# A change to a kernel

A Trainium2 kernel in raw Bass. Each change is traced through the code before it is run; then its result is given, and at the end why.

## The inputs

From the reference program:

~~~python
D_MODEL = 1024
BATCH = 1
SEQ = 256
DEPTH = 1
DEC_BATCH = 8
DEC_SEQ = 1
PAST_LEN = 1024
PAGE_SIZE = 128
SSM_EXPAND = 2
D_INNER = SSM_EXPAND * D_MODEL
SSM_HEAD_DIM = 64
SSM_HEADS = D_INNER // SSM_HEAD_DIM
SSM_GROUPS = 4
SSM_HEADS_PER_GROUP = SSM_HEADS // SSM_GROUPS
D_STATE = 128
CONV_WIDTH = 4
CONV_DIM = D_INNER + 2 * SSM_GROUPS * D_STATE
SSD_CHUNK = 128
ATTN_HEAD_DIM = 64
HEADS_PER_DIL_GROUP = 4
DIL_GROUPS = ((128, 1), (512, 4), (2048, 16))
N_ATTN_HEADS = HEADS_PER_DIL_GROUP * len(DIL_GROUPS)
ATTN_WIDTH = N_ATTN_HEADS * ATTN_HEAD_DIM
ATTN_OUT_WIDTH = HEADS_PER_DIL_GROUP * ATTN_HEAD_DIM
PROJ_SIZES = (D_INNER, CONV_DIM, SSM_HEADS, ATTN_WIDTH, ATTN_WIDTH, ATTN_WIDTH, D_MODEL, D_MODEL)
D_IN_PROJ = D_INNER + CONV_DIM + SSM_HEADS + 3 * ATTN_WIDTH + 2 * D_MODEL
N_EXPERTS = 32
TOP_K = 4
D_FF = D_MODEL
SWIGLU_LIMIT = 7.0
SWIGLU_ALPHA = 1.702
MOE_BLOCK = 128
ALPHA = (2.0 * DEPTH) ** 0.25
BETA = (8.0 * DEPTH) ** -0.25
~~~

The reference program's inputs, by name, type and shape:

~~~text
x_prompt: float32 [1, 256, 1024]
x_sample: float32 [8, 1, 1024]
state_ssm: float32 [1, 8, 32, 64, 128]
state_conv: float32 [1, 8, 3, 3072]
cache_kv_w128: float32 [1, 8, 128, 2, 4, 64]
cache_kv_w512: float32 [1, 8, 512, 2, 4, 64]
cache_kv_w2048: float32 [1, 8, 2048, 2, 4, 64]
w_in: float32 [1, 1024, 9504]
conv_w: float32 [1, 4, 3072]
conv_b: float32 [1, 3072]
dt_bias: float32 [1, 32]
a_log: float32 [1, 32]
d_skip: float32 [1, 32]
ssm_norm_g: float32 [1, 2048]
w_out_ssm: float32 [1, 2048, 1024]
w_out_attn: float32 [1, 256, 1024]
w_out: float32 [1, 1024, 1024]
ln1_g: float32 [1, 1024]
ln1_b: float32 [1, 1024]
w_router: float32 [1, 1024, 32]
b_router: float32 [1, 32]
w_gate_up: float32 [1, 32, 1024, 2048]
b_gate_up: float32 [1, 32, 2048]
w_down: float32 [1, 32, 1024, 1024]
b_down: float32 [1, 32, 1024]
ln2_g: float32 [1, 1024]
ln2_b: float32 [1, 1024]
~~~

## The kernel

This version passes the check below. Parts that the changes do not touch are left out, as marked.

~~~python
from contextlib import ExitStack
import numpy as np
import concourse.bass as bass
from concourse import mybir
F32 = mybir.dt.float32
F32R = mybir.dt.float32r
I32 = mybir.dt.int32
U32 = mybir.dt.uint32
ALU = mybir.AluOpType
ACT = mybir.ActivationFunctionType
X = mybir.AxisListType.X
P = 128
D = 1024
KT = D // P
TP, TS = 256, 8
T = TP + TS
INNER, HEADS, HP, NST, GROUPS = 2048, 32, 64, 128, 4
# ... lines 18 to 20 left out
ZT, XT, QT, GT = 16, 24, 18, 16
# ... lines 22 to 34 left out
NE, TOPK, FF = 32, 4, 1024
LIMIT, SW_ALPHA = 7.0, 1.702
BLK = 64
# ... lines 38 to 43 left out
N_SSM, N_ATT, N_OUT = 8, 1, 4
HSN = 2
GU_CH, DN_CH = 4, 2
SLOTS = 6
PAIR = GU_CH + DN_CH
NQ, QW = 4, 32
def bc(ap, shape):
    return ap.broadcast_to(shape)
def build(nc, x_prompt, x_sample, state_ssm, state_conv, cache_kv_w128, cache_kv_w512, cache_kv_w2048, w_in,
# ... lines 53 to 61 left out
    def S(name):
        if name not in sems:
            sems[name] = keep.enter_context(nc.semaphore(name))
        return sems[name]
# ... lines 66 to 68 left out
        def then(self, ins):
            self.n = self.n + 1
            ins.then_inc(self.sem, 1)
            self.eng.wait_ge(self.sem, self.n)
    with keep:
        def sb(stack, name, shape, dt=F32):
            return stack.enter_context(nc.sbuf_tensor(name, shape, dt))
        psum = keep.enter_context(nc.psum_tensor("psum", [P, 8, 512], F32))
        bank = [psum[:, i, :] for i in range(8)]
# ... lines 78 to 87 left out
        def stage(name):
            return S(next(s for s, names in STAGES.items() if name in names))
        def reached(name):
            s, names = next((s, names) for s, names in STAGES.items() if name in names)
            return S(s), names.index(name) + 1
        ident = sb(keep, "ident", [P, P])
        ones = sb(keep, "ones", [P, P])
        later = sb(keep, "later", [P, P])
        iota64 = sb(keep, "iota64", [P, BLK])
# ... lines 97 to 117 left out
        SM, XB = 0, 912
        QK = XB + XT * T
        ZA = QK + QT * T
        SA = ZA + ZT * T
# ... lines 122 to 132 left out
        qkv = place(QK, "qkv", [P, QT, T])
        zz = place(ZA, "zz", [P, ZT, T])
        gates = place(SA, "gates", [P, GT, T])
        xh = place(XX, "xh", [P, KT, T], F32R)
        xl = place(XX + KT * T, "xl", [P, KT, T], F32R)
        stsum = place(QK + 3936, "stsum", [P, XT, TS])
        stprod = place(QK + 4128, "stprod", [P, XT, TS, CW - 1])
        x_tok = place(ZA, "x_tok", [P, 3, D])
        wdt = place(QK + 1024, "wdt", [P, KT, HEADS])
        wdt_h = place(QK + 1280, "wdt_h", [P, KT, HEADS], F32R)
        wdt_l = place(QK + 1536, "wdt_l", [P, KT, HEADS], F32R)
        tail = place(QK, "tail", [11, XT, P])
        cs = place(QK + 12 * T, "cs", [P, XT, 32])
# ... lines 146 to 167 left out
        rstd = place(HA + 6208, "rstd", [P, GROUPS, T])
# ... lines 169 to 179 left out
        qk = place(QK, "qk", [P, 2, 3, 256])
        pj = place(QK + 1536, "pj", [P, TS, 3, QW])
        sown = place(QK + 2304, "sown", [P, 2, 256])
        own_head = place(QK + 2816, "own_head", [P, NQ])
        own_token = place(QK + 2824, "own_token", [P, NQ])
# ... lines 185 to 195 left out
        wmh = place(HA, "wmh", [P, 4, CH])
        wmx = place(XX, "wmx", [P, 2, CH])
        moe = ExitStack()
# ... lines 199 to 209 stand in the diff
        gate = sb(moe, "gate", [P, 3, TOPK])
        gsum = sb(moe, "gsum", [P, 3])
        pick = sb(moe, "pick", [P, 3, TOPK, NE])
        pick2 = sb(moe, "pick2", [P, 3, TOPK, NE])
        mask = sb(moe, "mask", [P, 3, NE])
        gm = sb(moe, "gm", [P, 3, NE])
        gmT = sb(moe, "gmT", [NE, T])
        strict = sb(moe, "strict", [P, P])
# ... lines 218 to 220 left out
        spare64 = sb(moe, "spare64", [P, NE])
        first64 = sb(moe, "first64", [P, NE])
        fold = sb(moe, "fold", [P, NE])
        lpart = sb(moe, "lpart", [P, T])
# ... lines 225 to 230 stand in the diff
        tab = sb(moe, "tab", [1, MAX_BLK + 5], I32)
        lnst = sb(moe, "lnst", [P, 3, 16])
        oneh = sb(moe, "oneh", [P, 3, BLK])
        ohg = sb(moe, "ohg", [P, 3, 2, BLK])
# ... lines 235 to 238 left out
        gsam = sb(moe, "gsam", [P, BLK])
# ... lines 240 to 245 left out
        ysamp = sb(moe, "ysamp", [TS, D])
        yjunk = sb(moe, "yjunk", [TS, D])
        sums = sb(moe, "sums", [TS, 8])
        x1T = [xres[:, t, 0:KT * r].rearrange("p (k i) -> p k i", k=KT) for t, r in ((0, P), (1, P), (2, TS))]
        part_cols = (slice(0, P), slice(P + TS, T), slice(P, P + TS))
# ... lines 251 to 282 left out
        def moe_slot(m):
            at = m % SLOTS
            two = (whm[:, 0:2, :], wmh[:, 0:2, :], wmh[:, 2:4, :], wmx[:, :, :], wnat[:, 0:2, :], wnat[:, 2:4, :])[at]
# ... lines 286 to 294 left out
        def _(sp):
# ... lines 296 to 363 left out
            def native(i):
                if i < RING:
                    sp.wait_ge(S("tile_done"), 2 * (N_PROJ - RING + i) + 2)
                else:
                    sp.wait_ge(S("native_used"), i - RING + 1)
                dst = wnat[:, native_slot(i), :]
                if i < N_SSM:
                    pair, half = divmod(i, 2)
# ... lines 372 to 409 left out
            for m in range(10):
                if m == 4:
# ... lines 412 to 414 left out
                    sp.wait_ge(S("native_used"), N_SSM + 1)
                elif m == 5:
                    sp.wait_ge(S("native_used"), N_SSM + 3)
# ... lines 418 to 421 left out
                elif m < 8:
# ... lines 423 to 451 left out
            for t in range(2):
                for half in range(2):
                    cols = slice(512 * half, 512 * half + 512)
                    sp.wait_ge(S("y_ready"), 2 * t + half + 1)
                    sp.dma_start(y_prompt[0, t * P:(t + 1) * P, cols], x1[:, t, cols]).then_inc(S("y_out"), 16)
            sp.wait_ge(S("y_out"), 64)
        @block.gpsimd
        def _(pool):
            own = Chain(pool, "pool_chain")
            g = nc.gpsimd
            g.memset(ones[:, :], 1.0).then_inc(stage("ones_ready"), 1)
            g.memset(step64[:, :], float(BLK)).then_inc(S("pool_z"), 1)
# ... lines 464 to 468 left out
            with nc.allow_non_contiguous_dma(reason="32 words"):
# ... lines 470 to 473 left out
            g.affine_select(out=later[:, :], in_=later[:, :], compare_op=ALU.is_ge, fill=0.0, base=0,
                            pattern=[[1, P]], channel_multiplier=-1).then_inc(S("consts_ready"), 1)
            g.iota(iota64[:, :], [[1, BLK]], base=1, channel_multiplier=0,
                   allow_small_or_imprecise_dtypes=True).then_inc(S("consts_ready"), 1)
            def c_tile(gi):
                pool.wait_ge(S("cexp_done"), gi + 1)
                ct = xbc[:, C0 + gi, P:2 * P].unsqueeze(1)
                g.tensor_tensor(ctile[:, :, :], ctile[:, :, :], bc(ct, [P, HPG, P]), ALU.mult).then_inc(
                    S("ctile_ready"), 1)
            for gi in range(GROUPS):
                c_tile(gi)
            for gi in range(GROUPS):
# ... lines 486 to 489 left out
            pool.wait_ge(S("yz_ready"), GROUPS + 1)
            for blk, base in enumerate((0, P, 0)):
                g.iota(reli[:, blk * P:(blk + 1) * P], [[-1, P]], base=base,
                       channel_multiplier=1).then_inc(S("rel_ready"), 1)
            pool.wait_ge(S("pssm_out"), 16 * GROUPS)
            g.iota(sback[:, :], [[-1, P]], base=P, channel_multiplier=0,
                   allow_small_or_imprecise_dtypes=True).then_inc(S("rel_ready"), 1)
# ... lines 497 to 502 stand in the diff
                    h = gi * HG + hg
                    g.tensor_scalar(pa[:, h, P:3 * P], pa[:, h, P:3 * P], ast[:, 7, 1, h:h + 1], None,
                                    ALU.mult).then_inc(S("pa_ready"), 1)
            for gi, (w, _) in enumerate(DIL):
                if w > TP:
                    dst = prompt_kv[gi][0, 0, 0:w - TP].rearrange("(p a) t h e -> p a (t h e)", p=P)
                    g.dma_start(dst, bc(zero[:, :].unsqueeze(1), [P, (w - TP) // P, 512])).then_inc(
                        S("zeros_out"), 16)
            pool.wait_ge(S("native_used"), N_SSM)
            g.memset(blkbase[:, :], 0.0).then_inc(S("pool_z"), 1)
            g.tensor_tensor(strict[:, :], later[:, :], ident[:, :], ALU.subtract).then_inc(S("ecol_ready"), 1)
            for dst, pattern, base in ((ecol[:, :], [[1, NE]], 0), (spare64[:, :], [[-BLK, NE]], BLK * (NE - 1)),
                                       (first64[:, :], [[BLK, NE]], 1),
                                       (limits[:, :, :].rearrange("p m e -> p (m e)"), [[BLK, TOPK], [0, NE]], BLK)):
                g.iota(dst, pattern, base=base, channel_multiplier=0,
                       allow_small_or_imprecise_dtypes=True).then_inc(S("ecol_ready"), 1)
            for n in range(MAX_OV):
                last = g.memset(ovc[0:1, n, :], float(n))
            last.then_inc(S("ecol_ready"), 1)
            g.iota(tabf[0:1, 0:MAX_BLK + 5], [[1, MAX_BLK + 5]], base=0, channel_multiplier=0,
                   allow_small_or_imprecise_dtypes=True).then_inc(S("ecol_ready"), 1)
# ... lines 524 to 526 left out
            def row_in_block(n, e):
                g.tensor_tensor(sl[:, :], slot[:, :, bass.ds(e, 1)].rearrange("p t e -> p (t e)"),
                                bc(blkbase[:, 0:1], [P, 3]), ALU.subtract).then_inc(S("sl_ready"), 1)
# ... lines 530 to 537 left out
            pool.wait_ge(*reached("slot_ready"))
# ... lines 539 to 544 left out
            with pool.Fori(1, nblk) as b:
# ... lines 546 to 550 left out
                pool.wait_ge(S("oneh_ready"), b + 1)
                row_in_block(b + 1, e2)
            rows_ = x1[0:TS, 2, :]
# ... lines 554 to 557 left out
            own.then(g.tensor_tensor(rows_, rows_, lnp[0:TS, 0, :], ALU.mult))
            g.tensor_tensor(rows_, rows_, lnp[0:TS, 1, :], ALU.add).then_inc(stage("ysamp_done"), 1)
# ... lines 560 to 562 left out
        def _(act):
# ... lines 564 to 601 left out
            def slot(m):
# ... lines 603 to 617 left out
                else:
                    a.activation(gates[:, m - G_AT, :], out, ACT.Sigmoid).then_inc(S("bank_free"), 1)
# ... lines 620 to 625 left out
            def tails_out(half):
                act.wait_ge(S("tail_psum"), 6 * half + 6)
# ... lines 628 to 635 left out
            for u in range(XT // 2):
                slot(2 * u)
                slot(2 * u + 1)
                if u == 0:
# ... lines 640 to 643 left out
                    a.activation(hcol[:, 2:3], hcol[:, 1:2], ACT.Exp).then_inc(S("dt_ln"), 1)
                if u == 1:
                    act.wait_ge(*reached("acum_ready"))
                    a.activation(dts[:, 4, 0:TP], dts[:, 4, 0:TP], ACT.Exp, scale=-1.0).then_inc(S("dt_exp"), 1)
                    a.activation(hcol[:, 4:5], acum[:, 1, P - 1:P], ACT.Exp).then_inc(S("dt_exp"), 1)
                    a.activation(dts[:, 7, 8:16], dts[:, 3, TP:T], ACT.Exp).then_inc(S("dt_exp"), 1)
# ... lines 650 to 671 left out
            def ssd_prepare(it):
# ... lines 673 to 679 left out
                if c == 1:
                    if gi:
                        act.wait_ge(S("ssd_y"), it - 1)
                    a.activation(ctile[:, :, :], lm, ACT.Exp).then_inc(S("cexp_done"), 1)
# ... lines 684 to 688 left out
                a.activation(lm, lm, ACT.Exp, scale=-1.0).then_inc(S("lexp_done"), 1)
# ... lines 690 to 719 left out
            act.wait_ge(S("ssd_y"), 2 * GROUPS)
            act.wait_ge(S("ssd_state"), 2 * GROUPS)
# ... lines 722 to 741 left out
            for gi in range(GROUPS):
                act.wait_ge(S("var_ready"), gi + 1)
                a.activation(rstd[:, gi, :], rstd[:, gi, :], ACT.Sqrt).then_inc(S("std_done"), 1)
            slot(68)
            slot(69)
            act.wait_ge(S("yz_ready"), GROUPS + 1)
# ... lines 748 to 751 left out
            slot(70)
            slot(71)
            act.wait_ge(*reached("qkvs_psum"))
            act.wait_ge(S("pssm_out"), 16 * GROUPS)
# ... lines 756 to 759 left out
            slot(72)
            slot(73)
# ... lines 762 to 781 left out
            for h in range(NH):
                act.wait_ge(S("amax_ready"), h + 1)
                a.activation(pa[:, h, 0:P], pa[:, h, 0:P], ACT.Exp, bias=ast[:, 1, 0, h:h + 1],
                             accum_out=ast[:, 2, 0, h:h + 1])
                a.activation(pa[:, h, P:3 * P], pa[:, h, P:3 * P], ACT.Exp, bias=ast[:, 1, 1, h:h + 1],
# ... lines 787 to 790 left out
            a.activation(ast[:, 5, :, :], ast[:, 5, :, :], ACT.Exp).then_inc(stage("aw_done"), 1)
# ... lines 792 to 810 left out
            a.activation(ss[:, :, :], ss[:, :, :], ACT.Exp).then_inc(stage("sexp_done"), 1)
# ... lines 812 to 814 left out
            a.activation(sst[:, 5, :], sst[:, 5, :], ACT.Exp).then_inc(stage("sw_done"), 1)
            act.wait_ge(*reached("pj_psum"))
            act.wait_ge(*reached("pj_clear"))
            for gi, (_, d) in enumerate(DIL):
# ... lines 819 to 821 left out
                             ACT.Copy).then_inc(S("pj_ready"), 1)
            act.wait_ge(S("oT_ready"), 3)
            act.wait_ge(S("kv_out"), 16 * 12)
            act.dma_start(xres[:, 0:2, :], x_prompt[0].rearrange("(t p) d -> p t d", p=P)).then_inc(S("xres_in"), 16)
# ... lines 826 to 833 stand in the diff
                act.wait_ge(S("var_ready"), GROUPS + nth + 1)
                a.activation(lnst[0:r, t, 14:15], lnst[0:r, t, 14:15], ACT.Sqrt).then_inc(S("std_done"), 1)
            deviation(2, 0)
            deviation(0, 1)
            act.wait_ge(S("x1T_psum"), 1)
            a.activation(x1T[2][:, :, :], bank[5][:, 0:KT * TS].rearrange("p (k i) -> p k i", k=KT), ACT.Copy).then_inc(
                S("x1T_ready"), 1)
            act.wait_ge(S("x1T_psum"), 2)
            a.activation(x1T[0][:, :, :], psum[:, 6:8, :].rearrange("p b (k i) -> p (b k) i", i=P), ACT.Copy).then_inc(
                S("x1T_ready"), 1)
            act.wait_ge(*reached("lpart0_psum"))
            a.activation(lpart[:, 0:P + TS], bank[4][:, 0:P + TS], ACT.Copy).then_inc(S("lpart_ready"), 1)
            deviation(1, 2)
            for half in range(2):
                act.wait_ge(S("x1T_psum"), 3 + half)
                a.activation(x1T[1][:, 4 * half:4 * half + 4, :], bank[half].rearrange("p (k i) -> p k i", i=P),
# ... lines 850 to 859 stand in the diff
            nblk = act.value_load(tab[0:1, MAX_BLK + 3:MAX_BLK + 4], min_val=NE, max_val=MAX_BLK)
            def sigmoid(b):
                act.wait_ge(S("gate_in"), b + 1)
# ... lines 863 to 867 left out
            def gate_rows(b):
                act.wait_ge(S("gt_done"), b + 1)
                a.activation(gtok[:, :], bank[2][:, 0:TP], ACT.Copy)
                a.activation(gsam[0:BLK, 0:TS], bank[2][0:BLK, TP:T], ACT.Copy)
                a.activation(gsam[BLK:P, QW:QW + TS], bank[2][BLK:P, TP:T], ACT.Copy).then_inc(S("gt_ready"), 1)
# ... lines 873 to 880 left out
            rows_, s = x1[0:TS, 2, :], sums
            a.activation(yjunk[:, :], rows_, ACT.Copy, scale=ALPHA).then_inc(S("ysamp_ready"), 1)
            act.wait_ge(S("sums_done"), 1)
            for half in range(2):
                a.activation(ysamp[:, 512 * half:512 * half + 512], bank[7][QW * half:QW * half + TS, :],
# ... lines 886 to 889 left out
            own.then(a.activation(s[:, 1:2], s[:, 0:1], ACT.Copy, scale=-1.0 / D))
            own.then(a.activation(yjunk[:, :], rows_, ACT.Square, bias=s[:, 1:2], accum_out=s[:, 3:4]))
            own.then(a.activation(s[:, 3:4], s[:, 3:4], ACT.Copy, scale=1.0 / D, bias=EPS))
# ... lines 893 to 901 left out
        def _(dve):
            v = nc.vector
            own = Chain(dve, "dve_chain")
            for k in range(KT):
                dve.wait_ge(S("xh_done"), k + 1)
                v.tensor_tensor(xl[:, k, :], bank[(k + 4) % 8][:, 0:T], xh[:, k, :].bitcast(F32), ALU.subtract).then_inc(
                    S("xl_done"), 1)
            def low(m):
# ... lines 910 to 912 left out
                v.tensor_tensor(half_of(wlow, m), half_of(wraw, m), high_of(m).bitcast(F32), ALU.subtract).then_inc(
# ... lines 914 to 917 left out
            v.tensor_tensor(wdt_l[:, :, :], wdt[:, :, :], wdt_h[:, :, :].bitcast(F32), ALU.subtract).then_inc(
# ... lines 919 to 930 left out
            own.then(v.tensor_tensor(stprod[:, :, :, :], cs[:, :, 5:29].rearrange("p f (b j) -> p f b j", j=CW - 1),
                                     bc(cs[:, :, 0:CW - 1].unsqueeze(2), [P, XT, TS, CW - 1]), ALU.mult))
# ... lines 933 to 947 left out
            v.tensor_copy(head4[:, :, :], bc(ident[0:HEADS, 0:HEADS].unsqueeze(2), [HEADS, HEADS, 4])).then_inc(
# ... lines 949 to 976 left out
            xs_ = xbc[:, X0:X0 + ZT, TP:T]
# ... lines 978 to 993 left out
            def ssd_scores(it):
# ... lines 995 to 997 left out
                v.tensor_tensor(lm, lm, bc(cbm[:, it % 2, :].unsqueeze(1), [P, HPG, P]), ALU.mult).then_inc(
                    S("scores_ready"), 1)
            def ssd_finish(it):
                gi, c = divmod(it, 2)
                cols = slice(c * P, (c + 1) * P)
# ... lines 1003 to 1059 left out
            dve.wait_ge(S("y_done"), 2 * GROUPS)
            dve.wait_ge(S("bank_free"), Q_AT)
            for i in range(ZT // 2):
                if i == 4:
                    dve.wait_ge(S("ysc_in"), 16)
                    v.tensor_tensor(xs_, ysf[:, :, :], xskip[:, :, :], ALU.add).then_inc(stage("ys_done"), 1)
                    dve.wait_ge(*reached("ys_done"))
                    v.tensor_tensor(zz[:, :, TP:T], zz[:, :, TP:T], xs_, ALU.mult).then_inc(S("yz_ready"), 1)
# ... lines 1068 to 1079 left out
            for gi in range(GROUPS):
                dve.wait_ge(S("std_done"), gi + 1)
# ... lines 1082 to 1135 left out
            def gated_a(pair):
                dve.wait_ge(S("native_used"), 2 * pair + 2)
# ... lines 1138 to 1145 left out
            def query_times_keys(b):
# ... lines 1147 to 1149 left out
                at = 2 * (b % 2)
# ... lines 1151 to 1153 left out
                v.tensor_tensor(pr[:, 0:2, :], keys01[:, :, b, :], bank[at].rearrange("p (g c) -> p g c", g=2), ALU.mult)
                v.tensor_tensor(pr[0:keys[2], 2, :], keys2[0:keys[2], b, :], bank[at + 1][0:keys[2], 0:256],
# ... lines 1156 to 1170 left out
            for gi, (w, d) in enumerate(DIL):
# ... lines 1172 to 1183 left out
            for gi in range(3):
                n = keys[gi]
                part = ss[:, gi * HG:(gi + 1) * HG, 0:n]
                at = bank[4][QW:QW + TS, 0:256] if gi == 2 else bank[4 + gi][0:TS, :]
                last = v.scalar_tensor_tensor(out=part, in0=at.rearrange("b (h j) -> b h j", j=n), scalar=SCALE, in1=part,
# ... lines 1189 to 1191 left out
            v.tensor_tensor(ss[:, :, :], ss[:, :, :], bc(sst[:, 0, :].unsqueeze(2), [TS, NH, P + 1]),
                            ALU.subtract).then_inc(stage("sarg_ready"), 1)
# ... lines 1194 to 1200 left out
            own.then(v.tensor_tensor(ss[:, :, :], ss[:, :, :], bc(sst[:, 7, :].unsqueeze(2), [TS, NH, P + 1]), ALU.mult))
            v.tensor_copy(sst[:, 1, :], sst[:, 7, :]).then_inc(stage("sp_ready"), 1)
            own.then(v.tensor_tensor(selfo[:, :].rearrange("b (h e) -> b h e", e=DH),
                                     vs.rearrange("b (h e) -> b h e", e=DH),
                                     bc(ss[:, :, P:P + 1], [TS, NH, DH]), ALU.mult))
# ... lines 1206 to 1212 left out
            v.tensor_tensor(sown[:, :, :].rearrange("p r (h e) -> p r h e", e=DH),
                            bank[5].rearrange("p (r h e) -> p r h e", r=2, e=DH),
                            bc(own_head[:, :].unsqueeze(1).unsqueeze(3), [P, 2, HG, DH]), ALU.mult).then_inc(
                S("sown_ready"), 1)
            dve.wait_ge(*reached("so_psum"))
            v.tensor_copy(oT[:, :, TP:T], bank[4][:, 0:2 * TS].rearrange("p (f b) -> p f b", b=TS)).then_inc(
                S("oT_ready"), 1)
# ... lines 1220 to 1225 stand in the diff
                ga = gates[:, 2 * pair:2 * pair + 2, :]
                v.tensor_tensor(ga, ga, gb, ALU.add).then_inc(S("merge_done"), 1)
            def statistics(t, nth):
                r = P if t < 2 else TS
                st = lnst[0:r, t, :]
                own.then(v.bn_aggr(st[:, 12:14], st[:, 0:12]))
                v.tensor_scalar(st[:, 14:15], st[:, 13:14], EPS, None, ALU.add).then_inc(S("var_ready"), 1)
            def scaled_rows(t, nth, done):
                r = P if t < 2 else TS
                st = lnst[0:r, t, :]
                for half in range(2):
                    cols = slice(512 * half, 512 * half + 512)
                    xs_ = x1[0:r, t, cols]
                    v.scalar_tensor_tensor(out=xs_, in0=xs_, scalar=st[:, 12:13], in1=lnp[0:r, 0, cols],
                                           op0=ALU.subtract, op1=ALU.mult)
                dve.wait_ge(S("std_done"), GROUPS + nth + 1)
                own.then(v.reciprocal(st[:, 14:15], st[:, 14:15]))
                for half in range(2):
                    cols = slice(512 * half, 512 * half + 512)
                    xs_ = x1[0:r, t, cols]
                    v.scalar_tensor_tensor(out=xs_, in0=xs_, scalar=st[:, 14:15], in1=lnp[0:r, 1, cols],
                                           op0=ALU.mult, op1=ALU.add).then_inc(S(done), 1)
            for z in (x1[:, 2, :], lg[:], ixf[:], gate[:], pick[:], mask[:]):
                last = v.memset(z, 0.0)
            own.then(last)
            v.memset(mx[:], 0.0)
            v.memset(cnt[:, 3, :], 1.0)
# ... lines 1253 to 1260 stand in the diff
                        cols = slice(256 * q, 256 * q + 256)
                        last = v.scalar_tensor_tensor(out=x1[0:r, t, cols], in0=xres[0:r, t, cols], scalar=ALPHA,
                                                      in1=bank[4][QW * q:QW * q + TS, 0:256], op0=ALU.mult, op1=ALU.add)
                    own.then(last)
                for half in range(2):
                    cols = slice(512 * half, 512 * half + 512)
# ... lines 1267 to 1282 stand in the diff
                own.then(v.tensor_tensor(pick[0:r, t, :, :], bc(ecol[0:r, :].unsqueeze(1), [r, TOPK, NE]),
                                         bc(ixf[0:r, t, 0:TOPK].unsqueeze(2), [r, TOPK, NE]), ALU.is_equal))
# ... lines 1285 to 1301 stand in the diff
            own.then(v.tensor_tensor(delta, incl, over_, ALU.subtract))
            own.then(v.scalar_tensor_tensor(out=delta, in0=delta, scalar=float(BLK), in1=spare64[:, :], op0=ALU.mult,
                                            op1=ALU.add))
            own.then(v.scalar_tensor_tensor(out=slot[:, :, :], in0=rank, scalar=float(BLK), in1=each_tile(delta),
                                            op0=ALU.is_ge, op1=ALU.mult))
# ... lines 1307 to 1316 stand in the diff
            own.then(v.tensor_tensor(gate[:, :, :], gate[:, :, :], bc(gsum[:, :].unsqueeze(2), [P, 3, TOPK]), ALU.mult))
            own.then(v.tensor_tensor(pick2[:, :, :, :].rearrange("p t j e -> p (t j) e"),
                                     pick[:, :, :, :].rearrange("p t j e -> p (t j) e"),
                                     bc(gate[:, :, :].rearrange("p t j -> p (t j)").unsqueeze(2), [P, 3 * TOPK, NE]),
# ... lines 1321 to 1326 left out
            own.then(v.tensor_tensor(ovc[:, :, :], ovc[:, :, :], bc(incl[0:1, :].unsqueeze(1), [1, MAX_OV, NE]),
# ... lines 1328 to 1337 left out
            def one_hot(n):
                dve.wait_ge(S("sl_ready"), n + 1)
                dve.wait_ge(S("ohg_ready"), n)
                v.tensor_tensor(oneh[:, :, :], bc(iota64[:, :].unsqueeze(1), [P, 3, BLK]),
                                bc(sl[:, :].unsqueeze(2), [P, 3, BLK]), ALU.is_equal).then_inc(S("oneh_ready"), 1)
            def gated(b):
                dve.wait_ge(S("oneh_ready"), b + 1)
                dve.wait_ge(S("gcol_ready"), b + 1)
                v.tensor_tensor(ohg[:, :, :, :], bc(oneh[:, :, :].unsqueeze(2), [P, 3, 2, BLK]),
                                bc(gcol[:, :].unsqueeze(2).unsqueeze(3), [P, 3, 2, BLK]), ALU.mult).then_inc(
                    S("ohg_ready"), 1)
            def hidden(b):
# ... lines 1350 to 1354 left out
                v.tensor_tensor(hb[:, :].rearrange("p (h f r) -> p h f r", h=2, r=QW),
                                hturn[:, :].rearrange("p (h f r) -> p h f r", h=2, r=QW),
                                bc(bcur[:, :].unsqueeze(1).unsqueeze(3), [P, 2, 2 * KT, QW]), ALU.add).then_inc(
# ... lines 1358 to 1386 left out
            for t in range(2):
                dve.wait_ge(S("sums_done"), 2 + t)
                for half in range(2):
                    cols = slice(512 * half, 512 * half + 512)
                    own.then(v.scalar_tensor_tensor(out=x1[:, t, cols], in0=x1[:, t, cols], scalar=ALPHA,
                                                    in1=bank[3 + 2 * t + half], op0=ALU.mult, op1=ALU.add))
                    last = v.bn_stats(lnst[:, t, 6 * half:6 * half + 6], x1[:, t, cols])
                own.then(last)
                if t == 1:
                    dve.wait_ge(*reached("ystd_ready"))
                    v.reciprocal(sums[:, 5:6], sums[:, 4:5]).then_inc(stage("yrstd_ready"), 1)
# ... lines 1398 to 1400 left out
        def _(pe):
# ... lines 1402 to 1443 left out
            def conv_tails(u):
# ... lines 1445 to 1449 left out
                for f in (2 * u, 2 * u + 1):
                    at = bank[3 + f // 4] if f < 12 else bank[f // 4 - 3]
# ... lines 1452 to 1477 left out
            mm(bank[2][:, 0:HEADS], ones[0:HEADS, :], dts[:, 6, 0:HEADS], start=True, stop=True).then_inc(stage("dt_psum"), 1)
# ... lines 1479 to 1482 left out
            def ssd_prepare(it):
                gi, c = divmod(it, 2)
                cols = slice(c * P, (c + 1) * P)
# ... lines 1486 to 1488 left out
                else:
                    pe.wait_ge(S("consts_ready"), 2)
# ... lines 1491 to 1495 left out
                mm(bank[1][:, P:2 * P], xbc[:, B0 + gi, cols], xbc[:, C0 + gi, cols], start=True, stop=True).then_inc(
# ... lines 1497 to 1527 left out
            def bc_spread(b):
# ... lines 1529 to 1532 left out
                for gi in range(GROUPS):
                    rows_ = slice(QW * gi, QW * gi + QW)
                    one = QW * gi + QW - TS + b
# ... lines 1536 to 1556 left out
            def square_sums(gi):
                pe.wait_ge(S("ysq_sum"), gi + 1)
                mm(bank[gi][:, 0:T], ones[:, :], ysq[:, gi % 2, 0, :], start=True, stop=True).then_inc(S("ss_psum"), 1)
# ... lines 1560 to 1567 left out
            pe.wait_ge(S("var_ready"), GROUPS)
            pe.wait_ge(S("hout_ready"), GROUPS)
# ... lines 1570 to 1589 left out
            def from_ssm(n):
                pair, r = divmod(n, 4)
# ... lines 1592 to 1595 left out
                if r == 0 and pair:
                    pe.wait_ge(S("a_read"), pair)
# ... lines 1598 to 1604 left out
                if r % 2:
                    last.then_inc(S("native_used"), 1)
# ... lines 1607 to 1618 left out
            def weights_times_v(m):
                hg, gi = divmod(m, 3)
                pe.wait_ge(S("pT_ready"), m + 1)
                rows_ = slice(DH * (hg % 2), DH * (hg % 2) + DH)
                cols = slice((hg // 2) * P, (hg // 2) * P + P)
                vcol = slice((hg % 2) * DH, (hg % 2) * DH + DH)
                vt = kvtok[:, :, 6 + 2 * gi + hg // 2, vcol]
                mm(bank[2][rows_, cols], vt[:, 0, :], pT[:, m % 2, 0:P], start=(gi == 0), stop=(gi == 2))
                mm(bank[3][rows_, cols], vt[:, 0, :], pT[:, m % 2, P:2 * P], start=(gi == 0), stop=False)
                mm(bank[3][rows_, cols], vt[:, 1, :], pT[:, m % 2, 2 * P:3 * P], start=False,
                   stop=(gi == 2)).then_inc(S("pv_done"), 1)
            def query_spread(b):
                if b >= 2:
                    pe.wait_ge(S("qk_made"), b - 1)
                one = bc(ident[0:TS, b:b + 1], [TS, P])
                q = qkvs[:, 0:6, :].rearrange("b f c -> b (f c)")
                at = 2 * (b % 2)
                mm(bank[at], one, q[:, 0:512], start=True, stop=True)
                mm(bank[at + 1][:, 0:256], one, q[:, 512:768], start=True, stop=True).then_inc(S("q_psum"), 1)
# ... lines 1638 to 1652 left out
            for n in range(NH + 1):
                if n == 4:
                    pe.wait_ge(S("qk_done"), TS)
                    pe.wait_ge(S("score_read"), NH)
                    for h in range(NH):
                        gi, hg = divmod(h, HG)
                        k = keys[gi]
                        at = bank[4][QW:QW + TS, hg * k:hg * k + k] if gi == 2 else bank[4 + gi][0:TS, hg * k:hg * k + k]
                        last = (mm if gi == 2 else tr)(at, stok[0:k, h, :], ident[0:k, 0:k])
# ... lines 1662 to 1691 left out
                    last = mm(bank[4][:, TS * f + NQ * r:TS * f + NQ * r + NQ], sown[:, r, f * P:(f + 1) * P],
                              own_token[:, :], start=False, stop=(r == 1))
            last.then_inc(stage("so_psum"), 1)
            def native_rows(i):
# ... lines 1696 to 1701 stand in the diff
                if m == 6:
                    pe.wait_ge(S("a_read"), 4)
                for a_ in range(2):
                    last = mm(bank[m][:, 0:T], w[:, a_, m * P:(m + 1) * P], oT[:, a_, :], start=(a_ == 0),
                              stop=(a_ == 1))
# ... lines 1707 to 1709 left out
            w = [native_rows(N_SSM + N_ATT + j) for j in range(N_OUT)]
            for k in range(KT):
                for q in range(NQ):
                    last = mm(bank[4][QW * q:QW * q + TS, 0:256], gates[:, k, TP:T], w[k // 2][:, k % 2, 256 * q:256 * q + 256],
                              start=(k == 0), stop=(k == KT - 1))
            last.then_inc(S("mix_psum"), 1)
            def turn_rows(t, ks):
                r = P if t < 2 else TS
                for k in ks:
                    at = (bank[6 + k // 4][:, (k % 4) * P:(k % 4 + 1) * P], bank[k // 4][:, (k % 4) * P:(k % 4 + 1) * P],
# ... lines 1720 to 1740 stand in the diff
                for q in range(NQ):
                    last = mm(at[QW * q:QW * q + QW, cols], wr[:, 4 * i + q, :], x1T[t][:, 4 * i + q, :], start=(i == 0),
                              stop=(i == 1))
                return last
            def logits_sum(t):
                at = (bank[5][:, P:P + NE], bank[3][:, 0:NE], bank[5][0:TS, P + NE:P + 2 * NE])[t]
# ... lines 1747 to 1761 stand in the diff
            for i in range(2):
                pe.wait_ge(S("x1T_ready"), 3 + i)
                last = logits_part(1, i)
# ... lines 1765 to 1784 stand in the diff
                        mm(bank[3 + 2 * t + half], gmT[:, t * P:(t + 1) * P], bdn[:, 512 * half:512 * half + 512],
                           start=True, stop=False)
                mm(bank[7][0:BLK, :], zero[:, 0:BLK], zero[:, :], start=True, stop=False)
                for half in range(2):
                    mm(bank[7][QW * half:QW * half + TS, :], gmT[:, TP:T], bdn[:, 512 * half:512 * half + 512],
                       start=False, stop=False)
            def gather(n):
                pe.wait_ge(S("oneh_ready"), n + 1)
                for h in range(2):
                    for t in range(3):
                        for q in range(NQ):
                            src = x1[:, t, :].rearrange("p (j q i a) -> p q j a i", q=NQ, i=QW, a=2)[:, q, :, :, :]
                            last = mm(bank[0][q * QW:(q + 1) * QW, 256 * h:256 * h + 256], oneh[:, t, h * QW:(h + 1) * QW],
                                      src, start=(t == 0), stop=(t == 2))
                last.then_inc(S("gath_done"), 1)
            def gate_up(b, m0, rep):
                pe.wait_ge(S("xst_ready"), b + 1)
                for j in range(GU_CH):
                    moe_landed(pe, m0 + j, rep)
                    w = moe_slot(m0 + j).rearrange("p (a u j q c) -> p a q u j c", a=2, u=2, j=2, q=NQ)
                    for a_ in range(2):
                        k = 2 * j + a_
                        for h in range(2):
                            for q in range(NQ):
                                last = mm(bank[h][q * QW:(q + 1) * QW, :], xst[:, h, k, :], w[:, a_, q, :, :, :],
                                          start=(k == 0), stop=(k == KT - 1))
                    last.then_inc(S("chunk_used"), 1)
            def down(b, m0, rep, final=False):
                pe.wait_ge(S("hst_ready"), b + 1)
                pe.wait_ge(S("gt_ready"), b + 1)
                for j in range(DN_CH):
# ... lines 1816 to 1819 left out
                    for c in range(4):
# ... lines 1821 to 1823 left out
                        for half in range(2):
                            col = c * D + 512 * half
                            last = mm(bank[2][BLK * half:BLK * half + BLK, :], hst[:, k, :, :].rearrange("p h r -> p (h r)"),
# ... lines 1827 to 1833 left out
            def combine(b, final):
                pe.wait_ge(S("orow_ready"), b + 1)
                if final:
                    mm(bank[7][0:BLK, :], gsam[:, :], orow[:, :], start=False, stop=True).then_inc(S("sums_done"), 1)
                for t in range(2):
                    for half in range(2):
                        rows_ = slice(BLK * half, BLK * half + BLK)
                        last = mm(bank[3 + 2 * t + half], gtok[rows_, t * P:(t + 1) * P], orow[rows_, :], start=False,
                                  stop=final)
                    if final:
# ... lines 1844 to 1849 stand in the diff
                r = P if t < 2 else TS
                last = tr(bank[3][0:NE, t * P:t * P + r], gm[0:r, t, :], ident[0:r, 0:r])
            last.then_inc(stage("gmT_psum"), 1)
            gate_up(0, 0, 0)
# ... lines 1854 to 1868 left out
_INS = ["x_prompt", "x_sample", "state_ssm", "state_conv", "cache_kv_w128", "cache_kv_w512", "cache_kv_w2048", "w_in",
        "conv_w", "conv_b", "dt_bias", "a_log", "d_skip", "ssm_norm_g", "w_out_ssm", "w_out_attn", "w_out", "ln1_g",
        "ln1_b", "w_router", "b_router", "w_gate_up", "b_gate_up", "w_down", "b_down", "ln2_g", "ln2_b"]
_KV = [w for w, _ in DIL]
_OUTS = ([(1, TP, D), (TS, 1, D), (1, 1, HEADS, HP, NST), (1, 1, CW - 1, CONV_DIM)]
# ... lines 1874 to 1876 left out
def kernel(**inputs):
# ... lines 1878 to 1885 left out
    for i, shape in enumerate(_OUTS):
# ... lines 1887 to 1890 left out
~~~

## The check

Each version is built for the chip and then run in the instruction-level simulator with its race detector on. The run must end, and the outputs must be finite and agree with the reference within bounds. A version can fail by a data race, a semaphore race, a deadlock, NaN or inf, wrong values, a read of memory that it has not written, or a refusal by the build. The simulator fills memory that was never written with NaN and refuses most reads of bytes that still belong to an earlier tile.

## Change 1, to the kernel above

~~~diff
--- before.py
+++ after.py
@@ -199,11 +199,13 @@
         xres = sb(moe, "xres", [P, 3, D])
         lnp = sb(moe, "lnp", [P, 2, D])
         bdn = sb(moe, "bdn", [NE, D])
+        sb(moe, "moe_gap", [P, QK - 6144])
+        x1 = sb(moe, "x1", [P, 3, D])
+        lg = sb(moe, "lg", [P, 3, NE])
         wr = sb(moe, "wr", [P, KT, NE])
         br = sb(moe, "br", [P, NE])
-        sb(moe, "moe_gap", [P, QK - 6432])
-        x1 = sb(moe, "x1", [P, 3, D])
-        lg = sb(moe, "lg", [P, 3, NE])
+        lncol = sb(moe, "lncol", [P, KT])
+        bw = sb(moe, "bw", [P, NE])
         mx = sb(moe, "mx", [P, 3, 8])
         ix = sb(moe, "ix", [P, 3, 8], U32)
         ixf = sb(moe, "ixf", [P, 3, 8])
@@ -225,6 +227,7 @@
         cnt = sb(moe, "cnt", [P, 4, NE])
         slot = sb(moe, "slot", [P, 3, NE])
         sl = sb(moe, "sl", [P, 3])
+        sl0 = sb(moe, "sl0", [P, 3])
         blkbase = sb(moe, "blkbase", [P, 1])
         ovc = sb(moe, "ovc", [1, MAX_OV, NE])
         tabf = sb(moe, "tabf", [1, MAX_BLK + 5])
@@ -497,6 +500,10 @@
             pool.wait_ge(S("scores_psum"), NH)
             pool.wait_ge(S("qkvs_ready"), 2)
             g.memset(pj[:, :, :, :], 0.0).then_inc(stage("pj_clear"), 1)
+            with nc.allow_non_contiguous_dma(reason="one column per partition"):
+                g.dma_start(wr[:, :, :], w_router[0].rearrange("(k p) e -> p k e", p=P)).then_inc(S("router_w"), 16)
+                g.dma_start(br[:, :], b_router.broadcast_to([P, NE])).then_inc(S("router_w"), 16)
+                g.dma_start(lncol[:, :], ln1_b[0].rearrange("(k p) -> p k", p=P)).then_inc(S("router_w"), 16)
             pool.wait_ge(*reached("coef_ready"))
             for hg in range(HG):
                 for gi in range(3):
@@ -826,8 +833,6 @@
             act.dma_start(xres[0:TS, 2, :], x_sample.rearrange("b s d -> (b s) d")).then_inc(S("xres_in"), 16)
             act.dma_start(lnp[:, 0, :], ln1_g.broadcast_to([P, D])).then_inc(S("xres_in"), 16)
             act.dma_start(lnp[:, 1, :], ln1_b.broadcast_to([P, D])).then_inc(S("xres_in"), 16)
-            act.dma_start(wr[:, :, :], w_router[0].rearrange("(k p) e -> p k e", p=P)).then_inc(S("router_in"), 16)
-            act.dma_start(br[:, :], b_router.broadcast_to([P, NE])).then_inc(S("router_in"), 16)
             act.dma_start(bdn[:, :], b_down[0]).then_inc(S("router_in"), 16)
             def deviation(t, nth):
                 r = P if t < 2 else TS
@@ -850,10 +855,11 @@
                              ACT.Copy).then_inc(S("x1T_ready"), 1)
             act.wait_ge(*reached("lpart1_psum"))
             a.activation(lpart[:, P + TS:T], bank[2][:, 0:P], ACT.Copy).then_inc(S("lpart_ready"), 1)
+            act.wait_ge(*reached("gdiff_ready"))
+            a.activation(gate[:, :, :], gate[:, :, :], ACT.Exp).then_inc(stage("gexp_done"), 1)
+            act.wait_ge(S("x1_done"), 6)
             act.dma_start(lnp[:, 0, :], ln2_g.broadcast_to([P, D])).then_inc(S("ln2_in"), 16)
             act.dma_start(lnp[:, 1, :], ln2_b.broadcast_to([P, D])).then_inc(S("ln2_in"), 16)
-            act.wait_ge(*reached("gdiff_ready"))
-            a.activation(gate[:, :, :], gate[:, :, :], ACT.Exp).then_inc(stage("gexp_done"), 1)
             act.wait_ge(*reached("gmT_psum"))
             a.activation(gmT[:, :], bank[3][0:NE, 0:T], ACT.Copy).then_inc(stage("gmT_ready"), 1)
             act.wait_ge(*reached("table_ready"))
@@ -1220,6 +1226,9 @@
             gated_a(3)
             for pair in range(KT // 2):
                 dve.wait_ge(S("branch_b"), pair + 1)
+                if pair == 0:
+                    dve.wait_ge(S("router_w"), 48)
+                    v.tensor_tensor(bw[:, :], bank[0][:, 288:288 + NE], br[:, :], ALU.add).then_inc(S("bw_ready"), 1)
                 gb = gates[:, KT + 2 * pair:KT + 2 * pair + 2, :]
                 own.then(v.tensor_tensor(gb, psum[:, 2 * pair:2 * pair + 2, 0:T], gb, ALU.mult))
                 dve.wait_ge(S("a_read"), pair + 1)
@@ -1253,8 +1262,11 @@
             own.then(v.memset(gsum[:], 1.0))
             own.then(v.tensor_reduce(fold[:, :], ident[:, :].rearrange("p (q e) -> p e q", e=NE), X, ALU.add))
             dve.wait_ge(S("xres_in"), 64)
-            for nth, t in enumerate((2, 0, 1)):
+            dve.wait_ge(S("ecol_ready"), 7)
+            dve.wait_ge(S("bw_ready"), 1)
+            def centred(nth, t):
                 r = P if t < 2 else TS
+                st = lnst[0:r, t, :]
                 dve.wait_ge(S("mix_psum"), nth + 1)
                 if t == 2:
                     for q in range(NQ):
@@ -1267,16 +1279,32 @@
                     if t < 2:
                         own.then(v.scalar_tensor_tensor(out=x1[0:r, t, cols], in0=xres[0:r, t, cols], scalar=ALPHA,
                                                         in1=bank[2 * t + half], op0=ALU.mult, op1=ALU.add))
-                    last = v.bn_stats(lnst[0:r, t, 6 * half:6 * half + 6], x1[0:r, t, cols])
+                    last = v.bn_stats(st[:, 6 * half:6 * half + 6], x1[0:r, t, cols])
                 own.then(last)
                 statistics(t, nth)
-                scaled_rows(t, nth, "x1_rows")
-            dve.wait_ge(S("router_in"), 48)
-            dve.wait_ge(S("ecol_ready"), 7)
+                for half in range(2):
+                    cols = slice(512 * half, 512 * half + 512)
+                    xs_ = x1[0:r, t, cols]
+                    v.scalar_tensor_tensor(out=xs_, in0=xs_, scalar=st[:, 12:13], in1=lnp[0:r, 0, cols],
+                                           op0=ALU.subtract, op1=ALU.mult).then_inc(S("x1_rows"), 1)
+            def one_over(nth, t):
+                r = P if t < 2 else TS
+                st = lnst[0:r, t, :]
+                dve.wait_ge(S("std_done"), GROUPS + nth + 1)
+                own.then(v.reciprocal(st[:, 14:15], st[:, 14:15]))
+            def normed(t, turned):
+                r = P if t < 2 else TS
+                dve.wait_ge(S("x1T_psum"), turned)
+                for half in range(2):
+                    cols = slice(512 * half, 512 * half + 512)
+                    xs_ = x1[0:r, t, cols]
+                    v.scalar_tensor_tensor(out=xs_, in0=xs_, scalar=lnst[0:r, t, 14:15], in1=lnp[0:r, 1, cols],
+                                           op0=ALU.mult, op1=ALU.add).then_inc(S("x1_done"), 1)
             logits = (bank[5][:, P:P + NE], bank[3][:, 0:NE], bank[5][0:TS, P + NE:P + 2 * NE])
             def choose(t):
                 r = P if t < 2 else TS
-                own.then(v.tensor_tensor(lg[0:r, t, :], logits[t], br[0:r, :], ALU.add))
+                own.then(v.scalar_tensor_tensor(out=lg[0:r, t, :], in0=logits[t], scalar=lnst[0:r, t, 14:15],
+                                                in1=bw[0:r, :], op0=ALU.mult, op1=ALU.add))
                 own.then(v.max(mx[0:r, t, :], lg[0:r, t, :]))
                 own.then(v.max_index(ix[0:r, t, :], mx[0:r, t, :], lg[0:r, t, :]))
                 own.then(v.tensor_copy(ixf[0:r, t, :], ix[0:r, t, :]))
@@ -1285,17 +1313,32 @@
                 v.tensor_reduce(mask[0:r, t, :], pick[0:r, t, :, :].rearrange("p j e -> p e j"), X,
                                 ALU.add).then_inc(S("mask_made"), 1)
                 v.tensor_scalar(gate[0:r, t, :], mx[0:r, t, 0:TOPK], mx[0:r, t, 0:1], None, ALU.subtract)
+            centred(0, 2)
+            centred(1, 0)
+            one_over(0, 2)
+            one_over(1, 0)
+            normed(2, 1)
+            normed(0, 2)
             dve.wait_ge(*reached("logits0_psum"))
             choose(0)
             choose(2)
+            centred(2, 1)
+            one_over(2, 1)
             dve.wait_ge(*reached("logits1_psum"))
             choose(1)
             v.tensor_copy(gsum[:, 0:1], gsum[:, 0:1]).then_inc(stage("gdiff_ready"), 1)
+            normed(1, 4)
             dve.wait_ge(*reached("rank_psum"))
-            rank, total = bank[6][:, 0:3 * NE].rearrange("p (t e) -> p t e", e=NE), bank[6][:, 3 * NE:4 * NE]
+            rank, total = bank[6][:, 0:3 * NE].rearrange("p (t e) -> p t e", e=NE), bank[7][:, 0:NE]
             over_, incl, delta, ones_ = cnt[:, 0, :], cnt[:, 1, :], cnt[:, 2, :], cnt[:, 3, :]
             def each_tile(ap):
                 return bc(ap.unsqueeze(1), [P, 3, NE])
+            dve.wait_ge(S("consts_ready"), 2)
+            dve.wait_ge(S("mask_made"), 3)
+            own.then(v.scalar_tensor_tensor(out=sl0[:, :].unsqueeze(2), in0=rank[:, :, 0:1], scalar=1.0,
+                                            in1=mask[:, :, 0:1], op0=ALU.add, op1=ALU.mult))
+            v.tensor_tensor(oneh[:, :, :], bc(iota64[:, :].unsqueeze(1), [P, 3, BLK]), bc(sl0[:, :].unsqueeze(2), [P, 3, BLK]),
+                            ALU.is_equal).then_inc(S("oneh_ready"), 1)
             own.then(v.tensor_tensor(above[:, :, :], bc(total.unsqueeze(1), [P, TOPK, NE]), limits[:, :, :], ALU.is_gt))
             own.then(v.tensor_reduce(over_, above[:, :, :].rearrange("p m e -> p e m"), X, ALU.add))
             own.then(v.tensor_tensor_scan(incl, ones_, over_, 0.0, ALU.mult, ALU.add))
@@ -1307,10 +1350,6 @@
             own.then(v.tensor_tensor(slot[:, :, :], slot[:, :, :], rank, ALU.add))
             own.then(v.tensor_tensor(slot[:, :, :], slot[:, :, :], each_tile(first64[:, :]), ALU.add))
             v.tensor_tensor(slot[:, :, :], slot[:, :, :], mask[:, :, :], ALU.mult).then_inc(stage("slot_ready"), 1)
-            dve.wait_ge(*reached("slot_ready"))
-            dve.wait_ge(S("consts_ready"), 2)
-            v.tensor_tensor(oneh[:, :, :], bc(iota64[:, :].unsqueeze(1), [P, 3, BLK]), bc(slot[:, :, 0:1], [P, 3, BLK]),
-                            ALU.is_equal).then_inc(S("oneh_ready"), 1)
             dve.wait_ge(*reached("gexp_done"))
             own.then(v.tensor_reduce(gsum[:, :], gate[:, :, :], X, ALU.add))
             own.then(v.reciprocal(gsum[:, :], gsum[:, :]))
@@ -1696,6 +1735,9 @@
                 native_ready(pe, i)
                 return wnat[:, native_slot(i), :].rearrange("p (a n) -> p a n", a=2)
             from_ssm(15)
+            pe.wait_ge(S("router_w"), 48)
+            for k in range(KT):
+                mm(bank[0][:, 288:288 + NE], bc(lncol[:, k:k + 1], [P, P]), wr[:, k, :], start=(k == 0), stop=(k == KT - 1))
             pe.wait_ge(S("oT_ready"), 3)
             w = native_rows(N_SSM)
             for m in range(KT):
@@ -1720,21 +1762,6 @@
                           bank[5][:, TS * k:TS * k + TS])[t]
                     last = tr(at, x1[0:r, t, k * P:(k + 1) * P], ident[0:r, 0:r])
                 last.then_inc(S("x1T_psum"), 1)
-            for t in range(2):
-                for j in range(N_OUT):
-                    for a_ in range(2):
-                        for half in range(2):
-                            last = mm(bank[2 * t + half], gates[:, 2 * j + a_, t * P:t * P + P],
-                                      w[j][:, a_, 512 * half:512 * half + 512], start=(j == 0 and a_ == 0),
-                                      stop=(j == N_OUT - 1 and a_ == 1))
-                    if j == N_OUT - 1:
-                        last.then_inc(S("mix_psum"), 1)
-                    elif t == 1:
-                        last.then_inc(S("native_used"), 1)
-                    if t == 1 and j == 2:
-                        pe.wait_ge(S("x1_rows"), 4)
-                        turn_rows(2, range(KT))
-                        turn_rows(0, range(KT))
             def logits_part(t, i):
                 at = bank[2] if t == 1 else bank[4]
                 cols = slice(0, P) if t == 1 else part_cols[t]
@@ -1747,15 +1774,40 @@
                 return mm(at, lpart[:, part_cols[t]], fold[:, :], start=True, stop=True)
             def rank_of(at, m, s, first, final):
                 return mm(bank[6][:, at * NE:(at + 1) * NE], m[:, :], mask[:, s, :], start=first, stop=final)
-            pe.wait_ge(S("router_in"), 48)
-            pe.wait_ge(S("x1T_ready"), 2)
-            for t in (0, 2):
-                logits_part(t, 0)
-                last = logits_part(t, 1)
-            last.then_inc(stage("lpart0_psum"), 1)
-            pe.wait_ge(S("lpart_ready"), 1)
-            logits_sum(0)
-            logits_sum(2).then_inc(stage("logits0_psum"), 1)
+            for t in range(2):
+                for j in range(N_OUT):
+                    for a_ in range(2):
+                        if t == 1 and j == 3 and a_ == 1:
+                            pe.wait_ge(S("lpart_ready"), 1)
+                            logits_sum(0)
+                            logits_sum(2).then_inc(stage("logits0_psum"), 1)
+                        for half in range(2):
+                            last = mm(bank[2 * t + half], gates[:, 2 * j + a_, t * P:t * P + P],
+                                      w[j][:, a_, 512 * half:512 * half + 512], start=(j == 0 and a_ == 0),
+                                      stop=(j == N_OUT - 1 and a_ == 1))
+                    if j == N_OUT - 1:
+                        last.then_inc(S("mix_psum"), 1)
+                    elif t == 1:
+                        last.then_inc(S("native_used"), 1)
+                    if t == 1 and j == 1:
+                        pe.wait_ge(S("x1_rows"), 4)
+                        turn_rows(2, range(KT))
+                        turn_rows(0, range(KT))
+                    if t == 1 and j == 2:
+                        pe.wait_ge(S("x1T_ready"), 2)
+                        for at in (0, 2):
+                            logits_part(at, 0)
+                            last = logits_part(at, 1)
+                        last.then_inc(stage("lpart0_psum"), 1)
+            pe.wait_ge(S("ecol_ready"), 7)
+            pe.wait_ge(S("mask_made"), 2)
+            rank_of(0, strict, 0, True, True)
+            rank_of(2, ones, 0, True, False)
+            rank_of(2, strict, 2, False, True)
+            for s in (0, 2):
+                rank_of(1, ones, s, s == 0, False)
+            for s in (0, 2):
+                mm(bank[7][:, 0:NE], ones[:, :], mask[:, s, :], start=(s == 0), stop=False)
             for i in range(2):
                 pe.wait_ge(S("x1_rows"), 5 + i)
                 turn_rows(1, range(4 * i, 4 * i + 4))
@@ -1765,20 +1817,12 @@
             last.then_inc(stage("lpart1_psum"), 1)
             pe.wait_ge(S("lpart_ready"), 2)
             logits_sum(1).then_inc(stage("logits1_psum"), 1)
-            pe.wait_ge(S("ecol_ready"), 7)
-            pe.wait_ge(S("mask_made"), 2)
-            rank_of(0, strict, 0, True, True)
-            rank_of(2, ones, 0, True, False)
-            rank_of(2, strict, 2, False, True)
-            for s in (0, 2):
-                rank_of(1, ones, s, s == 0, False)
             pe.wait_ge(S("mask_made"), 3)
             rank_of(1, strict, 1, False, True)
-            for s in range(3):
-                last = rank_of(3, ones, s, s == 0, s == 2)
-            last.then_inc(stage("rank_psum"), 1)
+            mm(bank[7][:, 0:NE], ones[:, :], mask[:, 1, :], start=False, stop=True).then_inc(stage("rank_psum"), 1)
             def experts_bias():
                 pe.wait_ge(*reached("gmT_ready"))
+                pe.wait_ge(S("router_in"), 16)
                 pe.wait_ge(*reached("zero_ready"))
                 for t in range(2):
                     for half in range(2):
@@ -1844,6 +1888,7 @@
                         last.then_inc(S("sums_done"), 1)
                 if not final:
                     mm(bank[7][0:BLK, :], gsam[:, :], orow[:, :], start=False, stop=False)
+            pe.wait_ge(S("x1_done"), 6)
             gather(0)
             pe.wait_ge(*reached("gm_ready"))
             for t in range(3):
~~~

### Trace

1. Hunks in order.
 - Allocation: `wr`, `br` move behind `lg`; `lncol` [P,8] and `bw` [P,32] are new; `moe_gap` becomes QK-6144.
 - New `sl0` [P,3].
 - Pool: three DMAs on new `router_w`, after `pj_clear`.
 - ACT: two `router_in` DMAs go; the `ln2_in` DMAs move behind the `gate` Exp and a wait on new `x1_done` 6.
 - DVE: `bw` from bank 0 columns 288:320; `scaled_rows` is split into `centred`, `one_over`, `normed`; `choose` scales by 1/std; `total` moves to bank 7; `oneh` comes from `sl0`.
 - PE: eight matmuls into bank 0; mix, turning, logits and rank are reordered; `experts_bias` waits `router_in` 16; `gather(0)` waits `x1_done` 6.

2. Addresses. `xres` 3072 + `lnp` 2048 + `bdn` 1024 = 6144 words, so the new gap keeps `x1` at moe offset QK; the old 6432 also counted `wr` 256 and `br` 32. After x1 (3072) and lg (96), `wr` is at 3168..3424 past QK if moe starts at offset 0, `br` to 3456, `lncol` to 3464, `bw` to 3496. The rest shifts by 328 words, then by 8 more after `sl`.

3. Is that range dead when the Pool DMAs fire? Of the printed users, `qk` (0..1536), `pj` (1536..2304), `sown` (to 2816) and `own_token` (2824..2828) end below 3168. `qkv` tile j occupies 264j, so 3168 starts tile 12, the first v tile. Printed v uses read `kvtok` and the qkvs rows instead of qkv. The Pool has waited `scores_psum` NH and `qkvs_ready` 2. The code turning v into `kvtok`, and several placements, are left out; no printed conflict exists.

4. Does the shift put early Pool constants over live data? Summing up to `gmT`: 3496 + 72 (mx, ix, ixf) + 15 + 768 + 192 + 264 = 4807, so `strict` begins near ZA = QK+4752. `zz` feeds `from_ssm`. The Pool writes `strict` after `pool.wait_ge(S("native_used"), N_SSM)`, which says that those matmuls are finished.

5. Pool DMA sources. `w_router[0]` as p,k,e matches `wr`; `ln1_b[0]` is D long since `ln1_b.broadcast_to([P, D])` is used elsewhere. Three increments of 16 meet only waits for 48, so no partial count is trusted. The DMAs sit before the wait on `coef_ready` and depend only on scores already issued, so PE's wait cannot hold them back.

6. bw matmul. lhsT is `lncol[:,k]` broadcast to [P,P] and rhs is `wr[:,k,:]`, so every row gets the sum of ln1_b times wr. Step-0 weights appear already in `query_spread`. Start at k=0, stop at k=7. Then m=0 writes `bank[0][:, 0:T]`, T=264, with start: the Trainium skill's PSUM page says that clears bits of the whole bank and leaves unwritten data. Columns 288:320 survive.

7. May bank 0 have a reader left, since the write precedes the `oT_ready` 3 wait? The last printed readers of bank 0 before it are the query products; `pe.wait_ge(S("qk_done"), TS)` at n == 4 passes before `from_ssm(15)`. Other uses are left out. DVE reads bw after `branch_b` 1, when both bank 0 groups are finished, while PE goes on in banks 2 and up; the mix into bank 0 needs the merged gates, made by later DVE operations (that wait is not printed).

8. Algebra. `centred` leaves (x-mean)*g; `choose` forms logits/std + (ln1_b@wr + br), equal to the old logits apart from rounding. `normed` multiplies by 1/std and adds the bias row. In `choose`, one tensor is PSUM and `bw` is SBUF: legal on VectorE.

9. Counts for t=2 and 0. `centred(0,2)` waits mix 1 and brings `x1_rows` to 2; `centred(1,0)` waits mix 2 and brings 4. PE at t=1, j=1 waits 4, then turns tiles 2 and 0: `x1T_psum` 1, 2. ACT meanwhile runs its two deviations, so `one_over` at GROUPS+1 and +2 is met. `normed(2,1)` and `normed(0,2)` wait exactly those transposes before overwriting x1.

10. Could j=2 or j=3 cycle? At j=2 PE waits `x1T_ready` 2; ACT needs only `x1T_psum` 1, 2. At j=3, a_=1 it waits `lpart_ready` 1; ACT needs `lpart0_psum`, already issued. ACT then enters `deviation(1, 2)`, needing mix 3, which PE reaches without ACT. DVE waits `logits0_psum`, runs `choose(0)` and `choose(2)` (mask_made 2), then `centred(2,1)`. No loop.

11. Open groups in banks 2 and 3 during this: turning writes banks 5, 6, 7; `logits_part` 0 and 2 write bank 4, whose mix values were consumed by `centred(0,2)`; logits sums write bank 5. No start hits banks 2 or 3, so accumulation continues.

12. Tile 1. `x1_rows` 5 and 6 release turning into banks 0 and 1, read earlier by `centred(1,0)`. `logits_part(1)` writes bank 2 and `logits_sum(1)` bank 3, after `centred(2,1)` read both. Then `choose(1)`, mask_made 3, `gdiff_ready`, `normed(1,4)`.

13. Rank now starts earlier. Bank 6 leaves columns 32:64 open and bank 7 leaves `total` open across the tile 1 work, which touches only banks 0 to 3. In bank 6 the last start is that group's own. ACT's read of banks 6:8 finished at `x1T_ready` 2. Each closes with one more matmul; splitting `total` from bank 6 prevents two open groups in one bank.

14. Removed waits. DVE's `router_in` 48 is replaced by `bw_ready` and `router_w`; PE's by `router_w`, with bdn guarded by `router_in` 16 in `experts_bias`. `ecol_ready` 7 moves forward: strict, four iotas, ovc and tabf make seven.

15. lnp reuse: ACT waits `x1_done` 6, from three `normed` calls of two. DVE issues `normed(1,4)` after `gdiff_ready` without needing `gexp_done`, so ACT is not stuck. Both lnp planes have been read.

16. `sl0` is (rank+1)*mask for expert 0, first64[0]=1. Rank 64 or more gives at least 65, outside iota 1..64; overflow slots were also outside. Unchosen rows give 0. Shapes are [P,3,1] each. `own.then` completes it before the one-hot. The dropped `slot_ready` wait served only the old read of `slot`; Pool keeps its own.

17. `gather(0)` needs normalised x1 and gets `x1_done` 6; rows past TS of tile 2 stay zero by memset. Bank 7 is rewritten by `experts_bias` only after `gmT_ready`, which follows `gm`, later than the read of `total` on DVE.

18. Forecast: no fault follows from printed lines. The riskiest access is the early DMA into the old v tiles, printed as guarded only by `scores_psum`, `qkvs_ready` and Pool order, with v consumers shown on `kvtok`; next is the bank 0 write, whose printed readers are closed by `qk_done`. A race there is the leading alternative; a pass is expected.

Verdict before the run: it passes the check (chance of passing: 75 in 100).

### Result

The version passed the check. It also gave the right result on a Trainium2 chip.

## Why change 1 passed

A near version failed with a data race:

~~~text
RaceCondition: Single-core race (core 0)
READ(lnp) without proper synchronization with prior op WRITE(lnp) that updates ln2_in to 32, but this READ only waited on ln2_in >= 0. The prior op is SDMA packets on HWDGE queue of Activation (qActDynamicHW) engines 0,1,2,3,4,5,6,7,8,9,10,11,12,13,14,15 (#26 on engine 0).
Prior Instruction I-1503 : ACT DMACopy out=[dt.float32@lnp_set+1024:[[2048, 128], [1, 1024]]] in=[dt.float32@in_ln2_b_dram_set:[[0, 128], [1, 1024]]] queue=qActDynamicHW mode=Copy oob_is_err=True cce_op=AluOpType.bypass single_packet=False ant_dge_precooked=True  update:S[ln2_in]+=16
[cut]
~~~

From that version to this one:

~~~diff
--- before.py
+++ after.py
@@ -856,8 +856,9 @@
             act.wait_ge(*reached("lpart1_psum"))
             a.activation(lpart[:, P + TS:T], bank[2][:, 0:P], ACT.Copy).then_inc(S("lpart_ready"), 1)
+            act.wait_ge(*reached("gdiff_ready"))
+            a.activation(gate[:, :, :], gate[:, :, :], ACT.Exp).then_inc(stage("gexp_done"), 1)
+            act.wait_ge(S("x1_done"), 6)
             act.dma_start(lnp[:, 0, :], ln2_g.broadcast_to([P, D])).then_inc(S("ln2_in"), 16)
             act.dma_start(lnp[:, 1, :], ln2_b.broadcast_to([P, D])).then_inc(S("ln2_in"), 16)
-            act.wait_ge(*reached("gdiff_ready"))
-            a.activation(gate[:, :, :], gate[:, :, :], ACT.Exp).then_inc(stage("gexp_done"), 1)
             act.wait_ge(*reached("gmT_psum"))
             a.activation(gmT[:, :], bank[3][0:NE, 0:T], ACT.Copy).then_inc(stage("gmT_ready"), 1)
~~~

The easiest break was the reuse of `lnp`. In the kernel before the change, `scaled_rows` read both planes of `lnp` for a tile before its rows were turned. After the change, the bias plane is read late: `normed(1,4)` comes after `gdiff_ready`, and it reads `lnp[0:r, 1, cols]`. So ACT's chain through `lpart1_psum` no longer shows that the last read of `lnp` is over.

The near version kept the two `ln2_in` DMAs directly after the `lpart` copy. Its message names the write: the DMA of `ln2_b` into `lnp_set+1024`, the second plane, with a READ that "only waited on ln2_in >= 0". The reader's id is cut off; likely it is the bias read in `normed(1,4)`.

Here `act.wait_ge(S("x1_done"), 6)` stands before both DMAs. Three `normed` calls with two increments each make six, so the value is reached only when every bias read has finished. The `gate` Exp now stands ahead of that wait, so it need not wait for the bias reads; leaving it behind would not have made a cycle, since `normed(1,4)` needs `x1T_psum` 4, not `gexp_done`. The rule comes from the message and the code: a DMA may not overwrite bytes that an unordered reader still needs.

The trace in hindsight. The forecast was right. Step 15 decided it: it counts six increments of `x1_done` and ties them to both planes of `lnp`. Step 18 nevertheless ranks "the early DMA into the old v tiles" as the riskiest access, while the near version failed at `lnp`.

Steps 3, 7 and 18 rested partly on left-out lines: the making of `kvtok`, other users of bank 0, and the wait for the merged gates. Step 2 took moe offset 0 conditionally. The passing run shows no race in the simulator at the places that steps 3 and 7 left open; the right result on the chip does not prove their order there.

To carry over. When a normalisation is split so that one parameter plane is read later than before, recheck every DMA that refills that buffer: one that overwrites that plane must be ordered after the last of the moved reads, as the wait on `x1_done` 6 does here.
